# A change to a kernel

A Trainium2 kernel in raw Bass. Each change is traced through the code before it is run; then its result is given, and at the end why.

## The inputs

From the reference program:

~~~python
D_MODEL = 1024
BATCH = 1
SEQ = 512
DEPTH = 2
CTX_LEN = 256
GRID_W = 64
ROPE_THETA = 10000.0
RMS_EPS = 1e-6
QBLK = 128
NEG_INF = -1e30
N_BRANCH = 3
MLA_HEADS = 8
MLA_NOPE = 64
MLA_ROPE = 32
MLA_V = 64
MLA_Q_RANK = 384
MLA_KV_RANK = 256
MLA_WIDTH = MLA_HEADS * MLA_V
MLA_SCALE = (MLA_NOPE + MLA_ROPE) ** -0.5
SWA_HEADS = 8
SWA_KV_HEADS = 2
SWA_GROUP = SWA_HEADS // SWA_KV_HEADS
SWA_HEAD_DIM = 64
SWA_WIDTH = SWA_HEADS * SWA_HEAD_DIM
SWA_KV_WIDTH = SWA_KV_HEADS * SWA_HEAD_DIM
WINDOW = 128
SWA_BAND = QBLK + 2 * WINDOW
SWA_SCALE = SWA_HEAD_DIM ** -0.5
AX_HEADS = 8
AX_KV_HEADS = 2
AX_GROUP = AX_HEADS // AX_KV_HEADS
AX_HEAD_DIM = 64
AX_WIDTH = AX_HEADS * AX_HEAD_DIM
AX_KV_WIDTH = AX_KV_HEADS * AX_HEAD_DIM
AX_SCALE = AX_HEAD_DIM ** -0.5
KV_SPLITS = (MLA_KV_RANK, MLA_ROPE, SWA_KV_WIDTH, SWA_KV_WIDTH, AX_KV_WIDTH, AX_KV_WIDTH)
Q_SPLITS = (MLA_Q_RANK, SWA_WIDTH, AX_WIDTH, MLA_WIDTH, SWA_WIDTH, AX_WIDTH, N_BRANCH * D_MODEL)
def setup_inputs(seed: int = 0) -> dict:
    key = jax.random.key(seed)
    ks = jax.random.split(key, 20)
    D = D_MODEL
    f32 = jnp.float32
    def nrm(k, shape, scale):
        return jax.random.normal(k, shape, f32) * scale
    return {
        'x': nrm(ks[0], (BATCH, SEQ, D), 1.0),
        'c': nrm(ks[1], (BATCH, D), 1.0),
        'ctx': nrm(ks[2], (BATCH, CTX_LEN, D), 1.0),
        'c_ctx': nrm(ks[3], (D,), 1.0),
        'ada_w': nrm(ks[4], (DEPTH, D, 3 * D), 0.5 * D ** -0.5),
        'ada_b': nrm(ks[5], (DEPTH, 3 * D), 0.02),
        'norm_w': 1.0 + nrm(ks[6], (DEPTH, D), 0.1),
        'w_in': nrm(ks[7], (DEPTH, D, IN_WIDTH), D ** -0.5),
        'mla_q_norm': 1.0 + nrm(ks[8], (DEPTH, MLA_Q_RANK), 0.1),
        'mla_w_uq': nrm(ks[9], (DEPTH, MLA_Q_RANK, MLA_HEADS * (MLA_NOPE + MLA_ROPE)), MLA_Q_RANK ** -0.5),
        'mla_kv_norm': 1.0 + nrm(ks[10], (DEPTH, MLA_KV_RANK), 0.1),
        'mla_w_ukv': nrm(ks[11], (DEPTH, MLA_KV_RANK, MLA_HEADS * (MLA_NOPE + MLA_V)), MLA_KV_RANK ** -0.5),
        'swa_sink': nrm(ks[12], (DEPTH, SWA_HEADS), 0.5),
        'ax_q_norm': 1.0 + nrm(ks[13], (DEPTH, AX_HEAD_DIM), 0.1),
        'ax_k_norm': 1.0 + nrm(ks[14], (DEPTH, AX_HEAD_DIM), 0.1),
        'w_o_mla': nrm(ks[15], (DEPTH, MLA_WIDTH, D), MLA_WIDTH ** -0.5),
        'w_o_swa': nrm(ks[16], (DEPTH, SWA_WIDTH, D), SWA_WIDTH ** -0.5),
        'w_o_ax': nrm(ks[17], (DEPTH, AX_WIDTH, D), AX_WIDTH ** -0.5),
        'w_out': nrm(ks[18], (DEPTH, D, D), D ** -0.5),
        'final_norm_w': 1.0 + nrm(ks[19], (D,), 0.1),
    }
def setup_inputs(seed=0):
    import zlib
    import numpy as np
    out = dict(_drawn_inputs(seed))
    spreads = {}
    factors = {'ctx': 4.329,
     'ada_b': 7.68,
     'norm_w': 6.974,
     'mla_q_norm': 8.0,
     'mla_w_uq': 4.461,
     'mla_kv_norm': 8.0,
     'swa_sink': 8.0,
     'ax_q_norm': 8.0,
     'ax_k_norm': 8.0}
    for name, (base, spread) in spreads.items():
        noise = np.random.default_rng([zlib.crc32(name.encode()), seed]).standard_normal(out[name].shape)
        drawn = base * np.exp(spread * noise) if base else spread * noise
        out[name] = jnp.asarray(drawn.astype(out[name].dtype))
    for name, factor in factors.items():
        out[name] = (out[name] * factor).astype(out[name].dtype)
    return out
~~~

## The kernel

This version passes the check below. Parts that the changes do not touch are left out, as marked.

~~~python
import concourse.bass as bass
from concourse import mybir
from contextlib import ExitStack
D = 1024
CTX, SEQ = 256, 512
TOK = CTX + SEQ
LAYERS = 2
P = 128
KD = D // P
TT_CTX, TT = CTX // P, TOK // P
HEADS, KVH, HD = 8, 2, 64
MLA_NOPE, MLA_ROPE, MLA_V = 64, 32, 64
MLA_K = MLA_NOPE + MLA_ROPE
Q_RANK, KV_RANK = 384, 256
KQ, KKV = Q_RANK // P, KV_RANK // P
# ... lines 16 to 27 left out
BRANCHES = ("mla", "swa", "ax")
SCALE = {"mla": float(MLA_K) ** -0.5, "swa": float(HD) ** -0.5, "ax": float(HD) ** -0.5}
V_C, V_CC = 0, KD
# ... lines 31 to 40 stand in the diff
ROPE_LAG, COPY_LAG = 7000, 3500
def tokens(group):
    return (0, CTX) if group == "c" else (CTX, SEQ)
def token_groups(l):
    return ("x", "c") if l + 1 < LAYERS else ("x",)
def token_tiles(l):
    return list(range(TT)) if l + 1 < LAYERS else list(range(TT_CTX, TT))
def x_first(l):
    return sorted(token_tiles(l), key=lambda tt: (tt < TT_CTX, tt))
def key_tiles(units):
    tiles, used = [], 4
    for kt in sorted({k for u in units for k in u["kts"]}):
        q = [i for i, u in enumerate(units) if kt in u["kts"]]
        if used + len(q) > 4:
            tiles.append([])
            used = 0
# ... lines 57 to 59 left out
def passes(l, branch):
    out = []
    for h in range(HEADS):
        for tt0 in list(range(TT_CTX, TT, 2)) + ([0] if "c" in token_groups(l) else []):
            tg, units = ("x" if tt0 else "c"), []
            for odd, tt in enumerate((tt0, tt0 + 1)):
# ... lines 66 to 74 left out
                else:
# ... lines 76 to 79 left out
                    at = 1024 if odd else lo
# ... lines 81 to 87 left out
def cost_of(cols, many=1):
    return many * max(109, cols / 2.4 + 13)
# ... lines 90 to 98 stand in the diff
    def emit(ev, **e):
        events.append(dict(ev=ev, **e))
# ... lines 101 to 105 left out
    def flush():
        while later:
            later.pop(0)[1]()
# ... lines 109 to 129 stand in the diff
        parts = max(1, round(cost / STEP))
        g = dict(kind=kind, bank=None, chunks=list(chunk_ids), parts=parts, act=act, dve=dve, hl=hl, **kw)
        def step(part):
            def run():
                if part == 0:
                    g["bank"] = bank()
                    g.update(n=n["acc"], before=bank_last[g["bank"]], needs=needs() if needs else {})
                    n["acc"] += 1
                    bank_last[g["bank"]] = g
                    if chunk_ids:
                        held[0], last_used[0] = chunk_ids[0] if oldest is None else oldest, chunk_ids[-1]
                        while n["split"] <= chunk_ids[-1]:
                            emit("W", c=n["split"])
                            n["split"] += 1
                    for c in chunk_ids:
                        chunk_last[c] = g["n"] + 1
                emit("G", g=g, part=part)
                now[0] += cost / parts
                if part == parts - 1:
                    for c in chunk_ids:
                        chunk_at[c] = now[0]
                    read_out()
                split_ahead()
                tick()
# ... lines 154 to 199 left out
    def run_all(steps):
        for run, _ in steps:
            run()
# ... lines 203 to 205 left out
    def project(kind, l, c, tg, src="h", co=0, m=P, width=P, k=KD, needs=None, **kw):
        need = needs or (lambda: dict(x_l=n["x"] - (TT_CTX if tg == "x" else 0)))
        return group(kind, (c,), l=l, mode="w", src=src, co=co, m=m, width=width, k=k, tg=tg, needs=need,
                     cost=cost_of(tokens(tg)[1], 3 * k), **kw)
    def roped(tg, squares=False):
        return dict(roped=True, hl=True, act=squares) if tg == "x" else dict(roped=False)
# ... lines 212 to 218 left out
    def step_of(fn):
        return [(fn, 0)]
    def high_low(what, **kw):
        def run():
            g = dict(kind=what, what=what, at=now[0], **kw)
            n["h"] += 1
            g["high_n"] = n["h"]
            emit("H", g=g)
            n["l"] += 1
            g["low_n"] = n["l"]
            emit("L", g=g)
            return g
# ... lines 231 to 247 left out
        issued, steps, credit, sums, first = {}, [], [0.0], [ps[0]["o"]], n["s"]
# ... lines 249 to 336 left out
        left = {b: sum(u["branch"] == b for u in units) for b in BRANCHES}
# ... lines 338 to 379 left out
    def ada(l, j):
        made = len(ada_made)
# ... lines 382 to 411 stand in the diff
                      before_z=og[BRANCHES[b - 1]] if b else 0) for tg in token_groups(l)]
        zs[BRANCHES[b], t] = gs
        return [s for g in gs for s in g["steps"]]
    def y_tile(l, b, t, og):
# ... lines 416 to 418 left out
        ys = [project("y", l, cy, tg, src="og", k=KO, branch=branch, t=t, of=gates[tg], hl=(b == 2), act=False,
                      needs=lambda: dict(l_done=og[branch])) for tg in token_groups(l)]
        return [s for g in list(gates.values()) + ys for s in g["steps"]]
    row_of = {}
    def square_rows(l, tt, xr):
        row_of[tt] = n["x"]
        emit("XQ", l=l, tt=tt, n=n["x"], xr=xr, xl=n["xl"])
        n["x"] += 1
# ... lines 427 to 433 stand in the diff
        tt, xr = added[-1]
        if l + 1 < LAYERS:
# ... lines 436 to 440 left out
        else:
            emit("FN", tt=tt, n=n["f"], xr=xr)
            n["f"] += 1
# ... lines 444 to 450 stand in the diff
                run_all(ada(0, j))
                if j in (3, 5):
# ... lines 453 to 514 left out
        usable[0] = TIGHT
# ... lines 516 to 519 left out
        def item(name, of, cost, ok, make, urgent=False, after=()):
# ... lines 521 to 537 left out
            def run():
                keys["ax"] = [high_low("kx", l=l, s=n["s"])()]
# ... lines 540 to 556 left out
        def y_item(b, t, after=()):
# ... lines 558 to 592 left out
        def to_og(branch, sums):
            for t in range(KO):
                g = high_low("og", t=t, l=l, o=sums, acc=n["acc"])()
            og[branch] = g["low_n"]
# ... lines 597 to 615 stand in the diff
        flush()
        y_ready = n["l"]
        gates = n["free"]
# ... lines 619 to 639 stand in the diff
        size = 4
        for s in shape[1:]:
            size *= s
        t = nc.alloc_sbuf_tensor_at(name, shape, dt, offset=base[0])
        base[0] += (size + 31) // 32 * 32
        return t
    h_hi, h_lo = fixed("h_hi", [P, KD, TOK], R), fixed("h_lo", [P, KD, TOK], R)
    w_raw, w_hi, w_lo = [], [], []
    def weight_slot(i, at):
        w_hi.append(nc.alloc_sbuf_tensor_at(f"w_hi{i}", [P, CHUNK], R, offset=at))
        w_raw.append(nc.alloc_sbuf_tensor_at(f"w_raw{i}", [P, CHUNK], F, offset=at + 4 * CHUNK))
        w_lo.append(nc.alloc_sbuf_tensor_at(f"w_lo{i}", [P, CHUNK], R, offset=at + 4 * CHUNK))
# ... lines 652 to 656 left out
    o_half = fixed("o_half", [P, 2 * P], F)
    ident, ones, blk = fixed("ident", [P, P], F), fixed("ones", [P, P], F), fixed("blk", [P, P], F)
# ... lines 659 to 665 stand in the diff
    nmax, nbias, esum, esink, einv = (fixed(k, [P, 8], F) for k in ("nmax", "nbias", "esum", "esink", "einv"))
    ssq, rstd = fixed("ssq", [P, TT], F), fixed("rstd", [P, TT], F)
# ... lines 668 to 671 left out
    def shared(name, shape, dt, at):
        size = 4
        for s in shape[1:]:
            size *= s
        ends.append(start + at + size)
        return nc.alloc_sbuf_tensor_at(name, shape, dt, offset=start + at)
# ... lines 678 to 680 left out
    pt = shared("pt", [P, 2, 2, SEQ], R, 36864)
    th = {"x": shared("th_x", [P, SEQ], F, 45056), "c": shared("th_c", [P, CTX], F, 47104)}
# ... lines 683 to 693 left out
    lat_r, ak_sq = shared("lat_r", [P, TOK], F, 18432), shared("ak_sq", [P, TOK], F, 21504)
    cq_sq = shared("cq_sq", [P, KQ, TOK], F, 75776)
# ... lines 696 to 704 stand in the diff
    v_rows, mask_f = shared("v_rows", [V_ROWS, P], F, 96256), shared("mask_f", [P, 2 * P], F, 96768)
    x_rows = t_in["x"][0, :, :].rearrange("(t p) d -> p t d", p=P)
    out_rows = out[0, :, :].rearrange("(t p) d -> p t d", p=P)
    small_loads = {
# ... lines 709 to 715 left out
    for l in range(LAYERS):
        r = V_L + l * V_PER
        small_loads["vec_load"] += [
            (v_rows[r + V_NORM:r + V_NORM + KD, :], t_in["norm_w"][l, :].rearrange("(k p) -> k p", p=P)),
            (v_rows[r + V_QN:r + V_QN + KQ, :], t_in["mla_q_norm"][l, :].rearrange("(k p) -> k p", p=P)),
            (v_rows[r + V_KVN:r + V_KVN + KKV, :], t_in["mla_kv_norm"][l, :].rearrange("(k p) -> k p", p=P))]
# ... lines 722 to 727 stand in the diff
    with ExitStack() as stack:
        def psum(name, cols):
            return stack.enter_context(nc.psum_tensor(name, [P, cols], F))
        acc = [psum("acc0", 512), psum("acc1", 512)]
        pv, wide, ptp = psum("pv", 512), psum("wide", 1536), psum("ptp", 1024)
        def semaphore(name):
# ... lines 734 to 740 stand in the diff
        w_hi_ready, w_lo_ready = semaphore("w_hi_ready"), semaphore("w_lo_ready")
        acc_done, ev_a, acc_free = semaphore("acc_done"), semaphore("ev_a"), semaphore("acc_free")
        h_done, l_done = semaphore("h_done"), semaphore("l_done")
        rope_link, rope_done, axt_ready = semaphore("rope_link"), semaphore("rope_done"), semaphore("axt_ready")
        stat_done, th_done = semaphore("stat_done"), semaphore("th_done")
        s_done, max_done, exp_done, norm_done = (semaphore(k) for k in ("s_done", "max_done", "exp_done", "norm_done"))
        inv_done, norm_act = semaphore("inv_done"), semaphore("norm_act")
# ... lines 748 to 750 left out
        x_f, x_b, x_h, x_l = (semaphore(k) for k in ("x_f", "x_b", "x_h", "x_l"))
# ... lines 752 to 755 left out
            def new(semaphore_, count):
                higher = count > seen.get(id(semaphore_), 0)
                if higher:
                    seen[id(semaphore_)] = count
                return higher
# ... lines 761 to 765 left out
        def f(ap):
            return ap.bitcast(F)
        def chunk_dma(c):
            kind, l = chunks[c][0], chunks[c][1]
            raw = w_raw[slot_of[c]][:, :]
            if kind == "win":
                c0, w = chunks[c][2:]
                return [(raw[:, 0:KD * w].rearrange("p (k c) -> p k c", k=KD),
                         t_in["w_in"][l, :, c0:c0 + w].rearrange("(k p) c -> p k c", p=P))]
            if kind == "v":
                half = chunks[c][2]
                rows = slice(half * D // 2, (half + 1) * D // 2)
# ... lines 778 to 783 stand in the diff
                return [(raw.rearrange("p (k c) -> p k c", k=KD // 2),
                         src[l, half * D // 2:(half + 1) * D // 2, j * 256:(j + 1) * 256].rearrange("(k p) c -> p k c", p=P))]
            if kind == "mk":
                h, hq = chunks[c][2:]
                got, at = [], 0
# ... lines 789 to 803 left out
        def chunk_size(c):
# ... lines 805 to 811 left out
            return KO * P if kind == "wo" else CHUNK
# ... lines 813 to 818 stand in the diff
            splits_to.append(split_count)
        @block.sync
# ... lines 821 to 833 stand in the diff
                    if new(pv_done, tiles):
                        sp.wait_ge(pv_done, tiles)
                    if reader:
                        if new(acc_done, reader):
                            sp.wait_ge(acc_done, reader)
                    sp.dma_start(a_row[4:5, slot, :], t_in["ada_b"][l:l + 1, j * 256:(j + 1) * 256]).then_inc(bias_load[slot], 16)
# ... lines 840 to 847 left out
        for e_ in events:
# ... lines 849 to 866 left out
        def e_of(u, c0=0, c1=None):
# ... lines 868 to 873 left out
        def xt_of(i):
            return wide[:, 0:D] if i % 2 == 0 else ptp[:, 0:D]
# ... lines 876 to 879 left out
        def matmuls(g):
            a = acc[g["bank"]]
            out_ = []
            def run(dst, pairs):
                for i, (lhs, rhs) in enumerate(pairs):
                    out_.append((dst, lhs, rhs, i == 0, i == len(pairs) - 1))
            def split3(lh, ll, rh, rl):
                return [(lh, rh), (lh, rl), (ll, rh)]
            mode = g["mode"]
            if mode == "w":
                s = slot_of[g["chunks"][0]]
                hi, lo = {"h": (h_hi, h_lo), "cq": (cq_hi, cq_lo), "ckv": (ckv_hi, ckv_lo), "og": (og_hi, og_lo)}[g["src"]]
                pairs = []
                for k in range(g["k"]):
                    c0 = k * g["width"] + g["co"]
                    w = slice(c0, c0 + g["m"])
                    pairs += [(w_hi[s][:, w], hi[:, k, cols(g["tg"])]), (w_lo[s][:, w], hi[:, k, cols(g["tg"])]),
                              (w_hi[s][:, w], lo[:, k, cols(g["tg"])])]
# ... lines 898 to 904 stand in the diff
                    for k in range(KD):
                        s = slot_of[g["chunks"][k // (KD // 2)]]
# ... lines 907 to 918 stand in the diff
                    pairs = []
                    for k in range(KKV):
                        c0 = g["co"] + k * 2 * MLA_V
                        wv = [w[s][:, c0:c0 + 2 * MLA_V] for w in (w_hi, w_lo)]
                        ts = slice(tt * P, (tt + 1) * P)
# ... lines 924 to 929 left out
            elif mode == "statq":
                for tt in g["tts"]:
                    ts = slice(tt * P, (tt + 1) * P)
                    if g["what"] == "mla":
                        run(a[:, 2 * tt:2 * tt + 2], [(cq_sq[:, t, ts], ones[:, 0:2]) for t in range(KQ)])
                    else:
                        sq = aq_sq_c[:, ts] if tt < TT_CTX else aq_sq_x[:, (tt - TT_CTX) * P:(tt - TT_CTX + 1) * P]
                        run(a[:, 2 * tt:2 * tt + 2], [(sq, blk[:, 0:P:HD])])
# ... lines 938 to 945 stand in the diff
            new = counting()
            if new(const_load, 16 * CONST_LOADS):
                pe.wait_ge(const_load, 16 * CONST_LOADS)
            if new(vec_load, 16 * VEC_LOADS):
                pe.wait_ge(vec_load, 16 * VEC_LOADS)
            nc.tensor.transpose(acc[0][:, 0:V_ROWS], v_rows[:, :], ident[0:V_ROWS, 0:V_ROWS]).then_inc(vec_done, 1)
# ... lines 952 to 955 left out
            for e in events:
                ev = e["ev"]
                if ev == "G":
                    g, part, mode = e["g"], e["part"], e["g"]["mode"]
                    if part == 0:
                        need = g["needs"]
# ... lines 962 to 967 left out
                        elif mode == "vm" or (mode == "w" and g["src"] != "og"):
                            if new(acc_free, need["acc_free"]):
                                pe.wait_ge(acc_free, need["acc_free"])
                            if new(l_done, need["l_done"]):
                                pe.wait_ge(l_done, need["l_done"])
                        elif mode in ("w", "wout"):
                            if new(l_done, need["l_done"]):
                                pe.wait_ge(l_done, need["l_done"])
# ... lines 976 to 984 stand in the diff
                            if new(bias_load[g["slot"]], 16 * need["loads"]):
                                pe.wait_ge(bias_load[g["slot"]], 16 * need["loads"])
                        if mode == "adaF":
# ... lines 988 to 994 stand in the diff
                        if before is not None and before["dve"] and before["kind"] not in ("statb", "statq"):
# ... lines 996 to 1002 left out
                    for i, (dst, lhs, rhs, first, last) in enumerate(mm[a:b]):
# ... lines 1004 to 1006 left out
                        ins = nc.tensor.matmul(dst, lhs, rhs, start=first, stop=last)
# ... lines 1008 to 1051 left out
                elif ev == "PV":
# ... lines 1053 to 1060 left out
                    for i, (kt, q0, q1, block0) in enumerate(t["blocks"]):
                        dst, b = pv[:, q0 * P:q1 * P], slice(block0 * P, (block0 + q1 - q0) * P)
                        nc.tensor.matmul(dst, v_of(pa, kt), pt_of(t, 0)[:, b], start=t["first"] and i == 0, stop=False)
                        ins = nc.tensor.matmul(dst, v_of(pa, kt), pt_of(t, 1)[:, b], start=False, stop=t["last"] and i == len(t["blocks"]) - 1)
                    ins.then_inc(pv_done, 1)
                elif ev == "XT":
# ... lines 1067 to 1069 left out
                    if new(exp_done, e["s"]):
                        pe.wait_ge(exp_done, e["s"])
                    if new(pt_lo_ready, e["pt"]):
                        pe.wait_ge(pt_lo_ready, e["pt"])
# ... lines 1074 to 1079 stand in the diff
        def pieces(g):
            tg, what, l = g.get("tg"), g["what"], g["l"]
# ... lines 1082 to 1084 left out
            N = size(tg) if tg else None
# ... lines 1086 to 1164 left out
        def _(act):
# ... lines 1166 to 1177 left out
            for e in events:
# ... lines 1179 to 1185 left out
                elif ev == "E" and e["g"]["act"]:
                    g = e["g"]
                    kind, src = g["kind"], acc[g["bank"]]
                    N = size(g["tg"]) if "tg" in g else None
# ... lines 1190 to 1281 left out
                elif ev == "OC":
# ... lines 1283 to 1288 left out
                    k = len(pa["units"]) * P
                    nc.scalar.activation(o_half[own, 0:k], pv[other, 0:k], ACT.Copy).then_inc(o_copied, 1)
# ... lines 1291 to 1296 stand in the diff
                    if e["l"] == 0:
                        act.dma_start(xres[:, TT_CTX:TT, :], x_rows).then_inc(x_load, 16)
                        act.dma_start(xres[:, 0:TT_CTX, :], t_in["ctx"][0, :, :].rearrange("(t p) d -> p t d", p=P)).then_inc(x_load, 16)
# ... lines 1300 to 1305 left out
                elif ev in ("XQ", "FN"):
# ... lines 1307 to 1327 left out
                    nc.scalar.activation(rstd[:, tt:tt + 1], ssq[:, tt:tt + 1], ACT.Sqrt, scale=1.0 / D, bias=eps_col[:, 0:1]).then_inc(x_stat, 1)
                elif ev == "XN":
                    tt, i = e["tt"], e["n"]
                    if new(x_inv, i + 1):
                        act.wait_ge(x_inv, i + 1)
# ... lines 1333 to 1342 stand in the diff
                    nc.scalar.activation(k_m[2][MLA_NOPE:MLA_K, :, :], f(k_m[0][MLA_NOPE:MLA_K, :, :]), ACT.Copy)
                elif ev == "XS":
                    if new(xr_done, e["xr"]):
                        act.wait_ge(xr_done, e["xr"])
# ... lines 1347 to 1353 left out
        def _(pool):
            new = counting()
            link = splits = tiles = 0
# ... lines 1357 to 1405 left out
        def _(dve):
            new = counting()
            chain = [0]
            def link(ins):
                chain[0] += 1
                ins.then_inc(chain_v, 1)
                if new(chain_v, chain[0]):
                    dve.wait_ge(chain_v, chain[0])
# ... lines 1414 to 1420 left out
            if new(vec_load, 16 * VEC_LOADS):
                dve.wait_ge(vec_load, 16 * VEC_LOADS)
            nc.vector.tensor_scalar(nsink[:, :], sink[:, :], -1.0, None, ALU.mult).then_inc(vec_ready, 1)
            if new(cs_th, 1):
                dve.wait_ge(cs_th, 1)
            link(nc.vector.scalar_tensor_tensor(cs_f[:, 1, :], cs_f[:, 0, :], 1.0, vec[:, 0:2 * KD], ALU.add, ALU.mult))
# ... lines 1427 to 1435 stand in the diff
                    g = e["g"]
                    kind, src = g["kind"], acc[g["bank"]]
                    tg = g.get("tg")
                    N = size(tg) if tg else None
                    if new(acc_done, g["n"] + 1):
                        dve.wait_ge(acc_done, g["n"] + 1)
# ... lines 1442 to 1490 left out
                    elif kind == "y":
# ... lines 1492 to 1497 left out
                        else:
                            nc.vector.scalar_tensor_tensor(t, t, 1.0, src[:, 0:N], ALU.add, ALU.mult).then_inc(acc_free, 1)
                            if new(acc_free, g["v"]):
                                dve.wait_ge(acc_free, g["v"])
                            nc.vector.tensor_tensor(y, y, t, ALU.add).then_inc(th_done, 1)
                    elif kind == "ada":
                        nc.vector.tensor_copy(a_row[0:4, g["slot"], :], src[0:4, 0:256]).then_inc(acc_free, 1)
# ... lines 1505 to 1514 stand in the diff
                            dve.wait_ge(x_load, 16 * X_LOADS[g["l"]])
                        if new(acc_free, g["gates"]):
                            dve.wait_ge(acc_free, g["gates"])
                        if new(xr_done, g["xr"] - 1):
                            dve.wait_ge(xr_done, g["xr"] - 1)
                        c = slice(g["j"] * 256, (g["j"] + 1) * 256)
                        nc.vector.tensor_tensor(x_add[:, :], src[:, 0:256], gate[:, s, c], ALU.mult).then_inc(acc_free, 1)
# ... lines 1522 to 1549 left out
                        nc.vector.tensor_scalar(nbias[:, r:r + 1], nmax[:, r:r + 1], rq[:, i, u["tt"]:u["tt"] + 1], None, ALU.mult).then_inc(max_done, 1)
# ... lines 1551 to 1569 left out
                elif ev == "O":
# ... lines 1571 to 1575 left out
                    nc.vector.tensor_tensor(o_half[own, 0:k], pv[own, 0:k], o_half[own, 0:k], ALU.add).then_inc(o_sum, 1)
                    if new(o_sum, pa["o"] + 1):
                        dve.wait_ge(o_sum, pa["o"] + 1)
                    if new(acc_free, pa["zs"]):
# ... lines 1580 to 1585 stand in the diff
                    i = V_L + e["l"] * V_PER + V_NORM
                    for s in range(2):
                        ins = nc.vector.scalar_tensor_tensor(mod_a[:, s, :], mod_col[:, KD:2 * KD, s], 1.0, vec[:, i:i + KD], ALU.add, ALU.mult)
                    ins.then_inc(mod_ready, 1)
# ... lines 1590 to 1608 left out
                elif ev == "XM":
# ... lines 1610 to 1613 left out
                    if new(mod_ready, e["mod"]):
                        dve.wait_ge(mod_ready, e["mod"])
# ... lines 1616 to 1627 stand in the diff
    rows, colsp = (pos // GRID_W).astype(np.float32), (pos % GRID_W).astype(np.float32)
    def table(quarter):
        d = 2 * quarter
        freq = np.float32(THETA) ** (-np.arange(0, d, 2, dtype=np.float32) / np.float32(d))
        cs, sn = [], []
# ... lines 1633 to 1661 left out
    arrays, t_in = {}, {}
# ... lines 1663 to 1665 left out
        t_in[name] = nc.dram_tensor("in_" + name, list(a.shape), mybir.dt.float32, kind="ExternalInput").ap()
# ... lines 1667 to 1670 left out
~~~

## The check

Each version is built for the chip and then run in the instruction-level simulator with its race detector on. The run must end, and the outputs must be finite and agree with the reference within bounds. A version can fail by a data race, a semaphore race, a deadlock, NaN or inf, wrong values, a read of memory that it has not written, or a refusal by the build. The simulator fills memory that was never written with NaN and refuses most reads of bytes that still belong to an earlier tile. The race detector takes semaphore waits and drains, with what follows from them, as order. Queue order serves between TensorE's matmuls and transposes, except in the row-tile case below; on another engine it does not order a compute instruction's write after an earlier compute instruction's read, whatever the distance. It also counts as data races, when nothing orders them, two engines on one PSUM bank and 32-partition quadrant, reads included; two matmuls from different row tiles of one tiling mode into one bank and quadrant; and two Pool instructions in which different Q7 cores both read or both write the same 16 partitions, the cores being counted from each operand's start partition. A wait on an engine's compute instruction covers its earlier compute instructions. Most reads of SBUF or PSUM bytes last written under another tensor's name are refused, padding included.

## Change 1, to the kernel above

~~~diff
--- before.py
+++ after.py
@@ -31,10 +31,13 @@
 V_L = 2 * KD
 V_NORM, V_QN, V_KVN, V_AXQ, V_AXK = 0, KD, KD + KQ, KD + KQ + KKV, KD + KQ + KKV + 1
 V_PER = KD + KQ + KKV + 2
-V_ROWS = V_L + LAYERS * V_PER
+V_B = V_L + LAYERS * V_PER
+V_ROWS = V_B + (LAYERS - 1) * 2 * KD
 K_ID, K_ONE, K_BLK, K_MPREV, K_MNEXT, K_SEL, K_END = 0, 128, 256, 384, 512, 640, 642
 CHUNK = 1024
-SLOTS, TIGHT, ROOMY = 7, 3, 4
+TIGHT, ROOMY = 3, 4
+HALF, SIDE = range(4, 10), range(10, 12)
+RAWS = 12
 E_UNITS = 4
 SUM_LAG = 6
 STEP, LOAD_LAG, HIGH_LAG, LOW_LAG = 900, 5000, 4500, 900
@@ -90,9 +93,9 @@
 def schedule():
     events, chunks, later = [], [], []
     whole = set()
-    slot_of, slot_prev, slot_pv, slot_last = [], [], [], {s: None for s in range(SLOTS)}
+    slot_of, slot_prev, slot_pv, slot_last = [], [], [], {s: None for s in range(RAWS)}
     n = dict(acc=0, ev_a=0, free=0, rope=0, stat=0, h=0, l=0, th=0, s=0, pt=0, o=0, x=0, f=0, xr=0, mod=0,
-             split=0, tab=0, axt=0, ada=0, xl=0)
+             split=0, tab=0, axt=0, ada=0, xl=0, ad=0, bias=0)
     bank_last = {0: None, 1: None}
     chunk_last, chunk_at, held, last_used, th_last = {}, {}, [0], [0], {0: None, 1: None}
     turn, usable, now = [0], [ROOMY], [0.0]
@@ -109,21 +112,24 @@
     def bank():
         turn[0] ^= 1
         return turn[0]
-    def chunk(kind, *where):
+    def chunk(kind, *where, slot=None):
         chunks.append((kind,) + where)
         c = len(chunks) - 1
-        slot = min(range(usable[0]), key=lambda s: -1 if slot_last[s] is None else slot_last[s])
+        if slot is None:
+            slot = min(range(usable[0]), key=lambda s: -1 if slot_last[s] is None else slot_last[s])
         slot_of.append(slot)
         slot_prev.append(slot_last[slot])
         slot_pv.append(n["pt"] if slot >= TIGHT else 0)
         slot_last[slot] = c
         return c
     def split_ahead():
+        while n["split"] < len(chunks) and n["split"] in whole:
+            n["split"] += 1
         c = n["split"]
         known = slot_prev[c] if c < len(chunks) else c - usable[0]
         if known is not None and (known >= held[0] or now[0] < chunk_at.get(known, 0) + LOAD_LAG):
             return
-        if c <= last_used[0] + max(2, usable[0] - 2):
+        if c - sum(w in whole for w in range(last_used[0], c)) <= last_used[0] + max(2, usable[0] - 2):
             emit("W", c=c)
             n["split"] += 1
     def group(kind, chunk_ids=(), oldest=None, hl=False, needs=None, act=True, dve=True, cost=0, **kw):
@@ -382,30 +388,50 @@
         ada_made.append(0)
         slot = made % 2
         cc = (chunk("ada", l, j, 0, made, n["pt"]), chunk("ada", l, j, 1))
-        plain = l == 0 and j in COLUMNS
-        if plain:
-            whole.update(cc)
-        steps = list(group("ada", cost=1900, chunk_ids=cc, act=False, mode="adaF" if plain else "ada", l=l, j=j, slot=slot,
+        whole.update(cc)
+        steps = list(group("ada", cost=1900, chunk_ids=cc, act=False, mode="adaF", l=l, j=j, slot=slot,
                            needs=lambda: dict(cs_ready=1))["steps"])
         shape = dict(act=False, l=l, j=j, slot=slot, needs=lambda: dict(acc_free=n["free"], loads=(n["ada"] + 1) // 2))
-        if j < 2 * D // 256:
-            steps += group("adaT", mode="adaT", **shape)["steps"]
-        else:
-            for s in range(len(token_groups(l))):
-                steps += group("adaG", mode="adaG", s=s, **shape)["steps"]
+        steps += group("adaT", mode="adaT", **shape)["steps"]
         def read():
             ada_made[made] = n["acc"]
-            if j == 2 * D // 256 - 1:
+            if j == 2 * KD * P // 256 - 1:
                 emit("MOD", l=l, free=n["free"])
                 n["mod"] += 1
         return steps + [(read, 0)]
+    def row_sums(l, third, slots):
+        sides = (0, 1) if third < 2 or l + 1 < LAYERS else (0,)
+        cc = []
+        def one(k):
+            c = chunk("adr", l, third, k, sides, slot=slots[k % len(slots)])
+            whole.add(c)
+            cc.append(c)
+            def run():
+                n["ad"] += 1
+                used[c] = n["ad"] if k < KD - 2 else None
+                emit("AD", c=c, k=k, sides=sides, n=n["ad"], s=n["s"], left=cc[KD - 2] if k == KD - 1 else None)
+            return step_of(run)
+        def spread():
+            shape = dict(chunk_ids=(cc[KD - 2], cc[KD - 1]), act=False, l=l, third=third, needs=lambda: dict(used=n["ad"]))
+            if third == 2:
+                gs = [group("adg", mode="adg", cost=cost_of(4 * 512), side=s, half=half, bias=n["bias"] + len(sides), **shape)
+                      for s in sides for half in range(2)]
+                n["bias"] += len(sides)
+                return [st for g in gs for st in g["steps"]]
+            g = group("adc", mode="adc", cost=cost_of(256, 16), **shape)
+            def read():
+                if third == 1:
+                    emit("MOD", l=l, free=n["free"])
+                    n["mod"] += 1
+            return g["steps"] + [(read, 0)]
+        return one, spread
     def load_rows(l):
         def run():
-            emit("XL", l=l, tail=True, acc=n["acc"])
+            emit("XL", l=l, tail=True, acc=n["acc"], ad=n["ad"])
             n["xl"] += 1
         return run
-    COLUMNS, GATES = range(2 * D // 256), range(2 * D // 256, 3 * D // 256)
-    ada_made = []
+    COLUMNS = range(2 * D // 256)
+    ada_made, used = [], {}
     def z_tile(l, b, t, zs, og):
         c = chunk("win", l, C_Z[BRANCHES[b]] + t * P, P)
         gs = [project("z", l, c, tg, branch=BRANCHES[b], t=t,
@@ -427,7 +453,7 @@
     def norm_rows(tt):
         emit("XN", tt=tt, n=row_of[tt])
     def turn_rows(tt):
-        emit("XT", tt=tt, n=row_of[tt], s=n["s"], pt=n["pt"])
+        emit("XT", tt=tt, n=row_of[tt], s=n["s"], pt=n["pt"], ad=n["ad"])
     def modulate_rows(tt):
         emit("XM", tt=tt, n=row_of.pop(tt), mod=n["mod"])
     def next_norm(l, added):
@@ -444,7 +470,7 @@
     for l in range(LAYERS):
         tgs, tts = token_groups(l), token_tiles(l)
         if l == 0:
-            emit("XL", l=0, tail=False, acc=0)
+            emit("XL", l=0, tail=False, acc=0, ad=0)
             n["xl"] += 1
             load_table("s")
             for j in COLUMNS:
@@ -597,19 +623,23 @@
         attention(l, ready, ready_v, zs, queue, to_og, put_off)
         flush()
         merge = []
+        gate_row, gate_sums = row_sums(l, 2, HALF)
+        shift_row, shift_sums = row_sums(l + 1, 0, [*HALF[2:], *HALF[:2]]) if l + 1 < LAYERS else (None, None)
+        rows_due = [(gate_row, k) for k in range(KD)] + [(shift_row, k) for k in range(KD) if shift_row]
+        due = (3, 3, 2, 3, 3, 2, 0, 0) if l + 1 < LAYERS else (2, 2, 2, 2, 0, 0, 0, 0)
+        sums_at = {3: gate_sums, 6: shift_sums} if l + 1 < LAYERS else {4: gate_sums}
         for t in range(KD):
-            if t == KD - 2:
-                usable[0] = ROOMY
+            if t == max(sums_at) + 1:
                 merge += step_of(load_rows(l))
             if t == 1 and l + 1 < LAYERS:
                 merge += step_of(lambda: scale_table(l + 1, V_AXK))
             merge += y_tile(l, 2, t, og)
             if t == 0:
-                usable[0] = SLOTS
-            if t % 2 == 0:
-                merge += ada(l, GATES[t // 2])
-            if l + 1 < LAYERS:
-                merge += ada(l + 1, t)
+                usable[0] = ROOMY
+            if t in sums_at:
+                merge += sums_at[t]()
+            for row, k in rows_due[sum(due[:t]):sum(due[:t + 1])]:
+                merge += row(k)
         if l + 1 < LAYERS:
             load_table("s")
         run_all(merge)
@@ -619,21 +649,30 @@
         if l + 1 == LAYERS:
             emit("FW", acc=n["acc"])
         added = []
+        side_row, side_sums = row_sums(l + 1, 1, SIDE) if l + 1 < LAYERS else (None, None)
+        halves, sides = [], []
         for j in range(D // 256):
-            cc = (chunk("wout", l, j, 0), chunk("wout", l, j, 1))
+            halves.append((chunk("wout", l, j, 0), chunk("wout", l, j, 1)))
+            if side_row:
+                sides += [side_row(2 * j), side_row(2 * j + 1)]
+        for j, cc in enumerate(halves):
             for tt in x_first(l):
+                if tt == x_first(l)[1] and j == 3 and side_row:
+                    run_all(side_sums())
                 g = go(group("wout", chunk_ids=cc, act=False, cost=cost_of(256, 3 * KD), mode="wout", l=l, j=j, tt=tt, xl=n["xl"],
                              gates=gates, needs=lambda: dict(l_done=y_ready)))
+                if sides and n["xr"] % 2 == 0:
+                    run_all(sides.pop(0))
                 if j == D // 256 - 1:
                     added.append((tt, g["xr"]))
                     next_norm(l, added)
         if l + 1 < LAYERS:
             emit("XS", l=l, xr=n["xr"])
-    return events, chunks, slot_of, slot_prev, slot_pv, chunk_last, whole, ada_made
+    return events, chunks, slot_of, slot_prev, slot_pv, chunk_last, whole, ada_made, used
 def build(nc, t_in, out):
     F, R = mybir.dt.float32, mybir.dt.float32r
     ALU, ACT, AX = mybir.AluOpType, mybir.ActivationFunctionType, mybir.AxisListType
-    events, chunks, slot_of, slot_prev, slot_pv, chunk_last, whole, ada_made = schedule()
+    events, chunks, slot_of, slot_prev, slot_pv, chunk_last, whole, ada_made, used = schedule()
     x_mid = nc.dram_tensor("x_mid", [SEQ, D], F, kind="Internal").ap()
     base = [(nc.sbuf_base + 31) // 32 * 32]
     def fixed(name, shape, dt):
@@ -659,7 +698,7 @@
     ident_r, mask_r = fixed("ident_r", [P, P], R), fixed("mask_r", [P, 2, P], R)
     sel = fixed("sel", [5, 2], F)
     vec, vec_sw = fixed("vec", [P, V_ROWS], F), fixed("vec_sw", [P, V_ROWS], F)
-    cs, cs_n = fixed("cs", [P, KD, 4], R), fixed("cs_n", [P, KD, 4], F)
+    cs_n = fixed("cs_n", [P, KD, 4], F)
     cs_f = fixed("cs_f", [P, 2, 2 * KD], F)
     mod_col, mod_a = fixed("mod_col", [P, 2 * KD, 2], F), fixed("mod_a", [P, 2, KD], F)
     rq = fixed("rq", [P, HEADS, TT], F)
@@ -696,9 +735,9 @@
     y_hi = shared("y_hi", [P, KD, TOK], R, 0)
     gate = shared("gate", [P, 2, D], F, 24576)
     weight_slot(TIGHT, start + 32768)
-    for i in range(ROOMY, SLOTS):
-        weight_slot(i, start + 100352 + (i - ROOMY) * 8 * CHUNK)
-    a_row, x_add = shared("a_row", [5, 2, 256], F, 40960), shared("x_add", [P, 256], F, 43008)
+    w_raw += [shared(f"w_raw{i}", [P, CHUNK], F, 100352 + (i - HALF[0]) * 4 * CHUNK) for i in HALF]
+    w_raw += [shared(f"w_raw{i}", [P, CHUNK], F, 40960 + (i - SIDE[0]) * 4 * CHUNK) for i in SIDE]
+    a_row, x_add = shared("a_row", [5, 2, 256], F, 40960), shared("x_add", [P, 256], F, 49152)
     xres = shared("xres", [P, TT, D], F, 100352)
     xn, x_mod = shared("xn", [P, 2, D], F, 75776), shared("x_mod", [P, 2, D], F, 83968)
     fin_w = shared("fin_w", [P, D], F, 92160)
@@ -722,6 +761,9 @@
         for v, name in ((V_AXQ, "ax_q_norm"), (V_AXK, "ax_k_norm")):
             for half in range(2):
                 small_loads["vec_load"].append((v_rows[r + v:r + v + 1, half * HD:(half + 1) * HD], t_in[name][l:l + 1, :]))
+    for l in range(1, LAYERS):
+        r = V_B + (l - 1) * 2 * KD
+        small_loads["vec_load"].append((v_rows[r:r + 2 * KD, :], t_in["ada_b"][l, 0:2 * D].rearrange("(k p) -> k p", p=P)))
     CONST_LOADS, VEC_LOADS = len(small_loads["const_load"]), len(small_loads["vec_load"])
     X_LOADS = [4, 5]
     assert max(ends) <= nc.sbuf_usable_end, (max(ends), nc.sbuf_usable_end)
@@ -734,7 +776,8 @@
             return stack.enter_context(nc.semaphore(name))
         const_load, vec_load, tab_load, fin_load = (semaphore(k) for k in ("const_load", "vec_load", "tab_load", "fin_load"))
         x_load, x_saved = semaphore("x_load"), semaphore("x_saved")
-        raw_load = [semaphore(f"raw_load{i}") for i in range(SLOTS)]
+        raw_load = [semaphore(f"raw_load{i}") for i in range(RAWS)]
+        ada_used, gate_load = semaphore("ada_used"), semaphore("gate_load")
         bias_load, out_saved = ([semaphore(f"{k}{i}") for i in range(2)] for k in ("bias_load", "out_saved"))
         vec_done, vec_ready, consts_ready = semaphore("vec_done"), semaphore("vec_ready"), semaphore("consts_ready")
         cs_th, cs_ready, mod_ready = semaphore("cs_th"), semaphore("cs_ready"), semaphore("mod_ready")
@@ -778,6 +821,9 @@
                 dst = raw.rearrange("p (k c) -> p k c", k=KD // 2)
                 return [(dst[:, :, i * P:(i + 1) * P], t_in["w_in"][l, rows, c0:c0 + P].rearrange("(k p) c -> p k c", p=P))
                         for i, c0 in enumerate((C_SV, C_AV))]
+            if kind == "adr":
+                third, k = chunks[c][2:4]
+                return [(raw, t_in["ada_w"][l, k * P:(k + 1) * P, third * D:(third + 1) * D])]
             if kind in ("ada", "wout"):
                 j, half = chunks[c][2:4]
                 src = t_in["ada_w" if kind == "ada" else "w_out"]
@@ -813,6 +859,7 @@
         loads = [0] * len(chunks)
         for c in range(len(chunks)):
             loads[c] = (0 if slot_prev[c] is None else loads[slot_prev[c]]) + 16 * len(chunk_dma(c))
+        th_all = max(e_["g"]["th"] for e_ in events if e_["ev"] == "E" and "th" in e_["g"] and e_["g"]["l"] == 0)
         split_count, splits_to = 0, []
         for c in range(len(chunks)):
             split_count += c not in whole
@@ -821,13 +868,25 @@
         def _(sp):
             new = counting()
             for c in range(len(chunks)):
-                if slot_prev[c] is not None:
-                    if new(acc_done, chunk_last[slot_prev[c]]):
-                        sp.wait_ge(acc_done, chunk_last[slot_prev[c]])
+                prev = slot_prev[c]
+                if prev is not None and used.get(prev) is not None:
+                    if new(ada_used, used[prev]):
+                        sp.wait_ge(ada_used, used[prev])
+                elif prev is not None:
+                    if new(acc_done, chunk_last[prev]):
+                        sp.wait_ge(acc_done, chunk_last[prev])
+                if slot_of[c] in SIDE:
+                    if new(th_done, th_all):
+                        sp.wait_ge(th_done, th_all)
                 if new(pv_done, slot_pv[c]):
                     sp.wait_ge(pv_done, slot_pv[c])
                 for dst, src in chunk_dma(c):
                     sp.dma_start(dst, src).then_inc(raw_load[slot_of[c]], 16)
+                if chunks[c][0] == "adr" and chunks[c][2:4] == (2, 0):
+                    l, sides = chunks[c][1], chunks[c][4]
+                    for s in sides:
+                        row = t_in["ada_b"][l:l + 1, 2 * D:3 * D]
+                        sp.dma_start(gate[:, s, :], row.to_broadcast([P, D])).then_inc(gate_load, 16)
                 if chunks[c][0] == "ada" and chunks[c][3] == 0:
                     l, j, _, made, tiles = chunks[c][1:]
                     slot, reader = made % 2, (ada_made[made - 2] if made >= 2 else 0)
@@ -898,7 +957,16 @@
                 if g.get("low_last"):
                     pairs = [pr for i, pr in enumerate(pairs) if i % 3 < 2] + pairs[2::3]
                 run(a[0:g["m"], 0:size(g["tg"])], pairs)
-            elif mode in ("vs", "wout", "ada", "adaF"):
+            elif mode == "adc":
+                for s in range(2):
+                    held_ = w_raw[slot_of[g["chunks"][s]]]
+                    for j in range(KD):
+                        at = 2 * (s * KD + j)
+                        run(a[:, at:at + 2], [(held_[:, j * P:(j + 1) * P], ones[:, 0:2])])
+            elif mode == "adg":
+                held_ = w_raw[slot_of[g["chunks"][g["side"]]]]
+                run(a[:, :], [(ones[:, :], held_[:, g["half"] * 512:(g["half"] + 1) * 512])])
+            elif mode in ("vs", "wout", "adaF"):
                 hi, lo = (h_hi, h_lo) if mode == "vs" else (y_hi, y_lo)
                 for i, tt in enumerate(g.get("tts", [g.get("tt")])):
                     pairs = []
@@ -907,12 +975,10 @@
                         w = slice((k % (KD // 2)) * 256, (k % (KD // 2) + 1) * 256)
                         if mode == "adaF":
                             pairs += [(cs_n[:, k, :], w_raw[s][:, w])]
-                        elif mode == "ada":
-                            pairs += [(cs[:, k, :], w_hi[s][:, w]), (cs[:, k, :], w_lo[s][:, w])]
                         else:
                             ts = slice(tt * P, (tt + 1) * P)
                             pairs += split3(hi[:, k, ts], lo[:, k, ts], w_hi[s][:, w], w_lo[s][:, w])
-                    run(a[0:4 if mode in ("ada", "adaF") else P, i * 256:(i + 1) * 256], pairs)
+                    run(a[0:4 if mode == "adaF" else P, i * 256:(i + 1) * 256], pairs)
             elif mode == "vm":
                 s = slot_of[g["chunks"][0]]
                 for i, tt in enumerate(g["tts"]):
@@ -938,8 +1004,6 @@
             elif mode == "adaT":
                 for i in range(2):
                     run(a[:, 2 * i:2 * i + 2], [(a_row[0:5, g["slot"], i * P:(i + 1) * P], sel[0:5, :])])
-            elif mode == "adaG":
-                run(a[:, 0:256], [(sel[0:5, g["s"]:g["s"] + 1].to_broadcast([5, P]), a_row[0:5, g["slot"], :])])
             return out_
         @block.tensor
         def _(pe):
@@ -976,9 +1040,12 @@
                         elif mode in ("statb", "statq"):
                             if new(ev_a, need["ev_a"]):
                                 pe.wait_ge(ev_a, need["ev_a"])
-                        elif mode in ("ada", "adaF"):
+                        elif mode == "adaF":
                             if new(cs_ready, 1):
                                 pe.wait_ge(cs_ready, 1)
+                        elif mode in ("adc", "adg"):
+                            if new(ada_used, need["used"]):
+                                pe.wait_ge(ada_used, need["used"])
                         else:
                             if new(acc_free, need["acc_free"]):
                                 pe.wait_ge(acc_free, need["acc_free"])
@@ -988,7 +1055,7 @@
                             for c in g["chunks"]:
                                 if new(raw_load[slot_of[c]], loads[c]):
                                     pe.wait_ge(raw_load[slot_of[c]], loads[c])
-                        elif g["chunks"]:
+                        elif g["chunks"] and mode not in ("adc", "adg"):
                             if new(w_lo_ready, splits_to[g["chunks"][-1]]):
                                 pe.wait_ge(w_lo_ready, splits_to[g["chunks"][-1]])
                         before = g["before"]
@@ -1074,6 +1141,8 @@
                     if i >= 2:
                         if new(x_f, i - 1):
                             pe.wait_ge(x_f, i - 1)
+                    if new(ada_used, e["ad"]):
+                        pe.wait_ge(ada_used, e["ad"])
                     for k in range(KD):
                         ins = nc.tensor.transpose(xt_of(i)[:, k * P:(k + 1) * P], xn[:, i % 2, k * P:(k + 1) * P], ident[:, :])
                     ins.then_inc(x_t, 1)
@@ -1291,6 +1360,8 @@
                 elif ev == "XL":
                     if new(acc_done, e["acc"]):
                         act.wait_ge(acc_done, e["acc"])
+                    if new(ada_used, e["ad"]):
+                        act.wait_ge(ada_used, e["ad"])
                     if e["tail"] and e["l"] > 0:
                         if new(x_saved, 16):
                             act.wait_ge(x_saved, 16)
@@ -1333,10 +1404,14 @@
                     nc.scalar.activation(xn[:, i % 2, :], xres[:, tt, :], ACT.Copy, scale=rstd[:, tt:tt + 1]).then_inc(x_n, 1)
                 elif ev == "XM":
                     tt, i = e["tt"], e["n"]
+                    m = x_mod[:, i % 2, :].rearrange("p (k t) -> p k t", k=KD)
+                    ts, up = slice(tt * P, (tt + 1) * P), KD // 2
                     if new(x_b, i + 1):
                         act.wait_ge(x_b, i + 1)
-                    m = x_mod[:, i % 2, :].rearrange("p (k t) -> p k t", k=KD)
-                    nc.scalar.activation(h_hi[:, :, tt * P:(tt + 1) * P], m, ACT.Copy).then_inc(x_h, 1)
+                    nc.scalar.activation(h_hi[:, 0:up, ts], m[:, 0:up, :], ACT.Copy)
+                    if new(x_f, i + 1):
+                        act.wait_ge(x_f, i + 1)
+                    nc.scalar.activation(h_hi[:, up:KD, ts], m[:, up:KD, :], ACT.Copy).then_inc(x_h, 1)
                 elif ev == "KC":
                     if new(l_done, e["l_done"]):
                         act.wait_ge(l_done, e["l_done"])
@@ -1427,9 +1502,7 @@
             link(nc.vector.tensor_scalar(cs_f[:, 0, :], cs_f[:, 1, :], 0.5, None, ALU.mult))
             silu = cs_f[:, 0, :].rearrange("p (s k) -> p k s", s=2)
             link(nc.vector.memset(cs_n[:, :, 2:4], 0.0))
-            link(nc.vector.tensor_copy(cs_n[:, :, 0:2], silu))
-            link(nc.vector.tensor_copy(cs[:, :, 0:2], silu))
-            nc.vector.tensor_tensor(cs[:, :, 2:4], silu, f(cs[:, :, 0:2]), ALU.subtract).then_inc(cs_ready, 1)
+            nc.vector.tensor_copy(cs_n[:, :, 0:2], silu).then_inc(cs_ready, 1)
             for e in events:
                 ev = e["ev"]
                 if ev == "E" and e["g"]["dve"]:
@@ -1505,10 +1578,17 @@
                     elif kind == "adaT":
                         nc.vector.tensor_copy(mod_col[:, 2 * g["j"]:2 * g["j"] + 2, :],
                                               src[:, 0:4].rearrange("p (b s) -> p b s", b=2)).then_inc(acc_free, 1)
-                    elif kind == "adaG":
-                        c0 = (g["j"] - 2 * D // 256) * 256
-                        which = 0 if g["s"] == 0 else 1
-                        nc.vector.tensor_copy(gate[:, which, c0:c0 + 256], src[:, 0:256]).then_inc(acc_free, 1)
+                    elif kind == "adc":
+                        cols_ = slice(g["third"] * KD, (g["third"] + 1) * KD)
+                        b0 = V_B + (g["l"] - 1) * 2 * KD
+                        got = src[:, 0:4 * KD].rearrange("p (s j a) -> p a j s", s=2, a=2)
+                        bias = vec[:, b0 + g["third"] * KD:b0 + (g["third"] + 1) * KD].unsqueeze(2).to_broadcast([P, KD, 2])
+                        nc.vector.tensor_tensor(mod_col[:, cols_, :], got[:, 0, :, :], bias, ALU.add).then_inc(acc_free, 1)
+                    elif kind == "adg":
+                        if new(gate_load, 16 * g["bias"]):
+                            dve.wait_ge(gate_load, 16 * g["bias"])
+                        row = gate[:, g["side"], g["half"] * 512:(g["half"] + 1) * 512]
+                        nc.vector.tensor_tensor(row, src[:, :], row, ALU.add).then_inc(acc_free, 1)
                     elif kind == "wout":
                         s = 0 if g["tt"] >= TT_CTX else 1
                         if new(x_load, 16 * X_LOADS[g["l"]]):
@@ -1580,6 +1660,25 @@
                         dve.wait_ge(acc_free, pa["zs"])
                     o = o_t[own, pa["h"] // 2, o_tokens(pa)]
                     nc.vector.scalar_tensor_tensor(o, o_half[own, 0:k], 0.5, o, ALU.mult, ALU.mult).then_inc(o_free, 1)
+                elif ev == "AD":
+                    c, k = e["c"], e["k"]
+                    raw = w_raw[slot_of[c]]
+                    if k == 0:
+                        if new(exp_done, e["s"]):
+                            dve.wait_ge(exp_done, e["s"])
+                    elif new(ada_used, e["n"] - 1):
+                        dve.wait_ge(ada_used, e["n"] - 1)
+                    if new(raw_load[slot_of[c]], loads[c]):
+                        dve.wait_ge(raw_load[slot_of[c]], loads[c])
+                    for s in e["sides"]:
+                        total = (wide, ptp)[s][:, 0:D]
+                        column = cs_n[:, k, s:s + 1]
+                        if k == 0:
+                            ins = nc.vector.tensor_scalar(total, raw[:, :], column, None, ALU.mult)
+                        else:
+                            dst = total if k < KD - 1 else (w_raw[slot_of[e["left"]]] if s == 0 else raw)[:, :]
+                            ins = nc.vector.scalar_tensor_tensor(dst, raw[:, :], column, total, ALU.mult, ALU.add)
+                    ins.then_inc(ada_used, 1)
                 elif ev == "MOD":
                     if new(acc_free, e["free"]):
                         dve.wait_ge(acc_free, e["free"])
@@ -1616,12 +1715,13 @@
                     if i >= 2:
                         if new(x_l, i - 1):
                             dve.wait_ge(x_l, i - 1)
-                    m = x_mod[:, i % 2, :].rearrange("p (k t) -> p k t", k=KD)
-                    w = xt_of(i).rearrange("p (k t) -> p k t", k=KD)
-                    nc.vector.tensor_tensor(m, w, mod_a[:, s, :].unsqueeze(2).to_broadcast([P, KD, P]), ALU.mult).then_inc(x_f, 1)
-                    if new(x_f, i + 1):
-                        dve.wait_ge(x_f, i + 1)
-                    nc.vector.tensor_tensor(m, m, mod_col[:, 0:KD, s].unsqueeze(2).to_broadcast([P, KD, P]), ALU.add).then_inc(x_b, 1)
+                    for k in range(KD):
+                        w = slice(k * P, (k + 1) * P)
+                        ins = nc.vector.tensor_scalar(x_mod[:, i % 2, w], xt_of(i)[:, w], mod_a[:, s, k:k + 1], mod_col[:, k, s:s + 1],
+                                                      ALU.mult, ALU.add)
+                        if k == KD // 2 - 1:
+                            ins.then_inc(x_b, 1)
+                    ins.then_inc(x_f, 1)
 def constants():
     import numpy as np
     pos = np.arange(SEQ)
~~~

### Trace

1. The hunks, in order.
 - Constants: `V_ROWS` grows, `SLOTS` goes, `HALF` is 4..9, `SIDE` is 10..11, `RAWS` is 12.
 - Schedule: `chunk` takes a fixed slot, `split_ahead` skips whole chunks, `row_sums` adds `AD` events and `adc`/`adg` groups, and `XL`/`XT` carry `ad`.
 - Merge and wout loops: gate, shift and scale rows are spread among the y and wout groups.
 - Memory: `cs` goes, raw-only slots are added, `x_add` moves to 49152, `v_rows` grows.
 - Semaphores: `ada_used`, `gate_load`, 12 `raw_load`; `x_b` and `x_f` change meaning.
 - SP: waits on `ada_used` and `th_done`, gate bias DMAs.
 - PE: modes `adc` and `adg`; `ada` and `adaG` go.
 - ACT: `XL` wait, `XM` in two halves.
 - DVE: `AD` sums in `wide`/`ptp`, readouts `adc`/`adg`, `XM` as eight `tensor_scalar`.

2. Vector rows. `V_L` = 16, `V_PER` = 8+3+2+2 = 15, `V_B` = 46, `V_ROWS` = 62. `v_rows` is 512 bytes per partition whatever its row count, so 96256..96768 still meets `mask_f` exactly. The transpose uses 62 partitions and 62 columns. The new load fills rows 46..61 with 16 rows of `ada_b[1, 0:2048]`, and `VEC_LOADS` comes from the list length. It closes.

3. Raw slots. Slots 4..9 span 100352..124928, and `xres` is 6*4096 = 24576 bytes from the same start, so the extent equals that of the three old 8 KiB slots. Slots 10 and 11 span 40960..49152, over the upper half of `pt` (36864..45056) and over `th_x`/`th_c`; `x_add` follows at 49152. `w_raw` is appended in order: 0..2, 3, 4..9, 10, 11, so the indices agree with the slots.
 Does a SIDE load overwrite live `pt` or `th`? SP waits `pv_done` for `slot_pv` (slot >= TIGHT) and `th_done` for `th_all`. How `g["th"]` is counted is left out, so nothing is held against it.

4. Gate rows, layer 0: `slots[k % 6]` gives 4,5,6,7,8,9,4,5. Row 6 reloads slot 4 after `sp.wait_ge(ada_used, used[prev])` for row 0; row 7 does the same for row 1. Shift rows take 6,7,8,9,4,5,6,7. Shift row 4 in slot 4 follows gate row 6, whose `used` is None, so SP waits `acc_done` of its chunk_last, past the `adg` matmuls. The reload distances close.

5. `AD`, first trip. With k = 0 DVE waits `exp_done`, then `raw_load`, and writes `wide[:, 0:1024]` for s=0 and `ptp[:, 0:1024]` for s=1. Can `ptp` still be read by attention? The raw load in slot 4 had itself waited `pv_done` to `n["pt"]`, and the PV product needs the finished pt tiles. It closes for the gate rows through that chain.

6. `AD`, middle trip, k = 3. DVE waits `ada_used` to n-1, so row 2's writes and reads are complete. Side 0 updates `wide` in place and side 1 updates `ptp`; both only read `raw`. `ins.then_inc(ada_used, 1)` sits on the last instruction, and a wait on it covers the earlier one. Nothing overlaps across sides.

7. `AD`, last trip, k = 7, gate of layer 0. `sides` is (0, 1), since `l + 1 < LAYERS`. `left` is `cc[6]`, slot 4; `raw` is slot 5. The destination is `(w_raw[slot_of[e["left"]]] if s == 0 else raw)[:, :]`.
 - s=0: reads `raw` (slot 5, 4096 bytes) and `wide`, writes slot 4. Row 6's read of slot 4 is complete through `ada_used` >= n-1.
 - s=1: reads `raw` (slot 5) and `ptp`, writes `raw` (slot 5).
 Does anything place side 1's write to slot 5 after side 0's read of slot 5? The loop body holds no wait and no increment between the two; the single `ins.then_inc(ada_used, 1)` stands after the loop. Both instructions are on DVE. The check states that queue order outside TensorE does not order a write after an earlier read, whatever the distance. The element-aligned in-place access inside side 1's own instruction is one instruction and is harmless, but side 0's read belongs to a different one. The Trainium skill's Vector page describes a pipeline flush after each op yet warns that it is a start-to-start gap, not a data-visibility fence, so it gives no recorded order here either. This is an unordered pair on the 4096 bytes of slot 5.

8. Does it recur? Shift (third 0, slot 7) and scale (third 1, slot 11) also run with two sides, so the pair appears three times in layer 0. Only the gate of layer 1, with sides (0,), is free of it.

9. Shift row 0 writes `wide` with no `ada_used` wait, after gate row 7 read it. At t=3 `gate_sums` comes first; the `adg` matmuls wait `ada_used` and the DVE readout waits `acc_done`, which carries the order once that readout precedes the row. When the readout is emitted is decided by left-out lines, so this stays open and is not needed.

10. `adc`: 16 outputs of two columns fill a[:, 0:32]; the rearrange `(s j a)` matches at = 2*(s*8+j). `adg`: `ones` times a 512-column half is one bank, and the bias row comes with `gate_load` 32 for layer 0 and 48 for layer 1. These operands are legal: one PSUM input and one SBUF input.

11. `XM`: `x_b` now rises after k = 3 and `x_f` after k = 7. ACT copies the lower half after `x_b` i+1 and the upper half after `x_f` i+1. PE's `x_f` i-1 still covers all eight reads of the PSUM tile. Each `tensor_scalar` touches its own 128 columns. It closes.

12. Hang check: SP's waits point to rows and groups scheduled earlier in event order, `ada_used` rises once per `AD`, and `gate_load` is issued right after its first raw load. No cycle appears in the printed lines.

13. Weighing: the pair in step 7 is certain on every schedule, since the two instructions are adjacent with no semaphore between them. Step 9 is only possible. Values would likely be right in order, so the forecast is that the race detector reports a DVE write to the raw slot against the preceding DVE read.

Verdict before the run: it fails with a data race (chance of passing: 8 in 100).

### Result

The version passed the check. It also gave the right result on a Trainium2 chip.

## Why change 1 passed

A near version read memory that it had not written, or went out of bounds:

~~~text
RuntimeError: Attempt to read data for sbuf tensor w_raw6_126 (id: 83) accessed memory that's potentially conflicting with
  - xres_134 (line 716, 
~~~

From that version to this one:

~~~diff
--- before.py
+++ after.py
@@ -630,5 +630,5 @@
         sums_at = {3: gate_sums, 6: shift_sums} if l + 1 < LAYERS else {4: gate_sums}
         for t in range(KD):
-            if t == KD - 2:
+            if t == max(sums_at) + 1:
                 merge += step_of(load_rows(l))
             if t == 1 and l + 1 < LAYERS:
~~~

The tightest place is the x load over the raw slots. `xres` starts at 100352, as do the `HALF` slots. Slot 6 is bytes 108544 to 112640, inside `xres`. In layer 0 the shift rows use slots 6, 7, 8, 9, 4, 5, 6, 7, so the two finished sums stay in slots 6 and 7 until `shift_sums` at t = 6.

`if t == max(sums_at) + 1:` puts `load_rows(l)` at t = 7. Its `XL` then records `acc=n["acc"]` after the `adc` group has been counted, and ACT's `act.wait_ge(acc_done, e["acc"])` holds the x DMAs until PE has read both slots.

The near version used `if t == KD - 2:`, which is t = 6, and appended the load before `sums_at[t]()`. Its `XL` count left that `adc` group out, so x could land first. The message names exactly `w_raw6` against `xres`; the reader is likely the `adc` matmul. In layer 1 `max(sums_at)` is 4, so t = 5 or 6 both follow the gate sums.

The deciding rule comes from the message and the check: most reads of bytes last written under another tensor's name are refused.

The trace in hindsight. Step 13 went wrong: it took side 1's write to `raw` after side 0's read, which step 7 called "an unordered pair", for one that the race detector would certainly report. The checker reported nothing. That does not make the two ordered under the stated queue-order rule, and no printed line explains why nothing was reported. Its reading of the Trainium skill's Vector page supplies no proof of a race: the measured warning there concerns a read after a write. The page does say that an op which is not held starts before the pipeline empties, so it gives no general order, and the chip result shows only that the values came out right. Step 8 counts the same pair again.

Step 3 set the slots beside `xres` but never asked when x is loaded relative to the shift sums. Comparing `max(sums_at) + 1` = 7 with `sums_at` key 6, and `acc=n["acc"]` in `load_rows`, would have shown the main risk and its guard. Step 9 left open the reuse of `wide`; the run reported no fault there.

To carry over. When a change parks results in buffers that a later load overlays, check that the load's recorded reader count is taken after the last group that reads them is scheduled, in each layer.
